# A change to a kernel

A Trainium2 kernel in raw Bass. Each change is traced through the code before it is run; then its result is given, and at the end why.

## The inputs

From the reference program:

~~~python
D_MODEL = 1024
BATCH = 1
SEQ = 256
DEPTH = 1
DEC_BATCH = 8
DEC_SEQ = 16
PAST_LEN = 128
CHUNK = 64
HEAD_DIM = 64
H_A = 8
H_B = 8
D_A = H_A * 2 * HEAD_DIM
D_B = H_B * HEAD_DIM
BAND_CHUNKS = 8
REL_CLIP = 128
Q_BLOCK = 128
SPLITS = [D_A, 2 * D_A, 3 * D_A, 3 * D_A + D_B, 3 * D_A + 2 * D_B, 3 * D_A + 3 * D_B,
          3 * D_A + 3 * D_B + D_MODEL]
N_IN = 3 * D_A + 3 * D_B + 2 * D_MODEL
N_EXPERTS = 64
TOP_K = 8
N_GROUP = 8
TOPK_GROUP = 4
D_EXPERT = 256
ROUTED_SCALE = 2.5
EXPERT_BLOCK = 256
ALPHA = (2 * DEPTH) ** 0.25
BETA = (8 * DEPTH) ** -0.25
LN_EPS = 1e-5
NEG = -1e30
kernel_name = "streaming_diffattn_chunkband_moe_step"
~~~

The reference program's inputs, by name, type and shape:

~~~text
x_prompt: float32 [1, 256, 1024]
x_sample: float32 [8, 16, 1024]
cache_k_diff: float32 [1, 8, 128, 8, 2, 64]
cache_v_diff: float32 [1, 8, 128, 8, 128]
cache_k_band: float32 [1, 8, 128, 8, 64]
cache_v_band: float32 [1, 8, 128, 8, 64]
c_prompt: float32 [1, 1024]
c_sample: float32 [8, 1024]
w_ada: float32 [1, 1024, 6144]
b_ada: float32 [1, 6144]
w_in: float32 [1, 1024, 6656]
b_in: float32 [1, 6656]
lambda_q1: float32 [1, 64]
lambda_k1: float32 [1, 64]
lambda_q2: float32 [1, 64]
lambda_k2: float32 [1, 64]
subln_g: float32 [1, 128]
rel_bias: float32 [1, 8, 257]
p_a: float32 [1, 1024, 1024]
p_b: float32 [1, 512, 1024]
w_out: float32 [1, 1024, 1024]
ln1_g: float32 [1, 1024]
ln1_b: float32 [1, 1024]
w_router: float32 [1, 1024, 64]
e_bias: float32 [1, 64]
w1: float32 [1, 64, 1024, 256]
w3: float32 [1, 64, 1024, 256]
w2: float32 [1, 64, 256, 1024]
ws1: float32 [1, 1024, 256]
ws3: float32 [1, 1024, 256]
ws2: float32 [1, 256, 1024]
ln2_g: float32 [1, 1024]
ln2_b: float32 [1, 1024]
~~~

## The kernel

This version passes the check below. Parts that the changes do not touch are left out, as marked.

~~~python
from contextlib import ExitStack
import concourse.bass as bass
import concourse.mybir as mybir
import numpy as np
ALU = mybir.AluOpType
ACT = mybir.ActivationFunctionType
AX = mybir.AxisListType
F32 = mybir.dt.float32
F16 = mybir.dt.float16
I32 = mybir.dt.int32
U32 = mybir.dt.uint32
F32R = mybir.dt.float32r
P = 128
D = 1024
KD = D // P
SEQ, NSEQ, NF, PAST = 256, 8, 16, 128
NC = 1 + NSEQ
NT = 3
TOK = NT * P
CHUNK = 64
HD = 64
HA = HB = 8
DA, DB = HA * 2 * HD, HB * HD
NU = 12
CLIP = 128
N_IN = 3 * DA + 3 * DB + 2 * D
CW = 512
E, TOPK, NG, TOPG, F = 64, 8, 8, 4, 256
# ... lines 29 to 31 left out
XB = E + (TOK * TOPK - E * (BASE + 1)) // SLOTS
NBLK = PAIRS + XB
# ... lines 34 to 37 left out
SM = HD ** -0.5
# ... lines 39 to 63 left out
def make_link(eng, sem):
    count = [0]
    def link(ins):
        count[0] += 1
        ins.then_inc(sem, 1)
        eng.wait_ge(sem, count[0])
# ... lines 70 to 73 left out
def condition_and_project(nc, t, constants):
    PS = t.PS
    with ExitStack() as ctx:
        sb = lambda n, s, d=F32: ctx.enter_context(nc.sbuf_tensor(n, s, d))
        sem = t.phase_semaphore
        NM = 2 * D // CW
        ORDER = (2, 0, 3, 1)
        spare = t.alibi_p[:, :, :].rearrange("p h x -> p (h x)")
        mod_T = spare[:, 0:NM * P].rearrange("p (c n) -> p c n", c=NM)
        mod_c = spare[:, NM * P:2 * NM * P].rearrange("p (c n) -> p c n", c=NM)
        c_rows = spare[0:NC, 2 * NM * P:2 * NM * P + D]
        bias_c = t.obT[:, :, :].rearrange("p k q -> p (k q)")[:, 0:NM * P].rearrange("p (c n) -> p c n", c=NM)
        nT, cT, u_hi, u_lo, w_hi, w_lo = t.hT, t.cT, t.u_hi, t.u_lo, t.w_hi, t.w_lo
        ln = layer_norm_state(t, sb, sem, "_1")
        c_in, bias_in, x_in = sem("c_in"), sem("bias_in"), [sem(f"x_in{n}") for n in range(NT)]
        ada_in = [sem(f"ada_in{i}") for i in range(2 * NM)]
        flat = [x[:, :, :].rearrange("p a b -> p (a b)") for x in (t.qT, t.kT, t.V)]
        ada = [x[:, 4 * CW * h:4 * CW * h + 4 * CW] for x in flat for h in range(2)]
        ada += [x[:, :, :].rearrange("p a b -> p (a b)")[:, 0:4 * CW] for x in (t.oaT, t.band_p)]
        ada = [x.rearrange("p (k n) -> p k n", k=4) for x in ada]
        silu_done, ct_mm, ct_zero, ct_done = sem("silu_done"), sem("ct_mm"), sem("ct_zero"), sem("ct_done")
        n_done, nt_mm, nt_ev = sem("n_done"), sem("nt_mm"), sem("nt_ev")
        ada_mm, ada_ev, modt_mm, modt_ev = sem("ada_mm"), sem("ada_ev"), sem("modt_mm"), sem("modt_ev")
        u_done, ut_hi, ut_lo = sem("u_done"), sem("ut_hi"), sem("ut_lo")
        cond_step = sem("cond_dve")
        keys = t.X[:, :, :].rearrange("p n d -> p (n d)").rearrange("p (a n d) -> p a n d", a=2, n=NT)
        b_col = sb("b_col", [P, NU])
        lent = t.hT[:, :, :].rearrange("p k q -> p (k q)")
        b_row = lent[:, 0:2 * CW].rearrange("p (i n) -> p i n", i=2)
        gate = lent[:, 2 * CW:4 * CW].rearrange("p (i n) -> p i n", i=2)
        b_q = lent[:, 4 * CW:4 * CW + 2 * P].rearrange("p (i n) -> p i n", i=2)
        mod_q = lent[:, 5 * CW:5 * CW + 2 * P].rearrange("p (i n) -> p i n", i=2)
        win_in = [sem(f"win_in{i}") for i in range(2)]
        wada = (t.oaT[:, :, :].rearrange("p k q -> p (k q)").rearrange("p (k n) -> p k n", n=CW),
                t.obT[:, :, :].rearrange("p k q -> p (k q)")[:, 0:2 * CW].rearrange("p (k n) -> p k n", n=CW))
        A0, NA = 2 * D // CW, 4 * D // CW
# ... lines 110 to 116 stand in the diff
        z_mm, z_ev_act, z_ev_dve = sem("z_mm"), sem("z_ev_act"), sem("z_ev_dve")
        kt_mm, kt_ev, v_out = sem("kt_mm"), sem("kt_ev"), sem("v_out")
        k_out = [sem(f"k_out{i}") for i in range(2)]
        NCH = N_IN // CW
        RC = [c for c in range(NCH) if c not in QC]
        KEYS = list(KC)
        FLIPS = 6
        jobs = [(c, i) for c in range(NCH) for i in range(4 if c in QC else NT)]
        of_chunk = [[n for n, j in enumerate(jobs) if j[0] == c] for c in range(NCH)]
        act_jobs = [n for n, (c, _) in enumerate(jobs) if c in QC]
        dve_jobs = [n for n, (c, _) in enumerate(jobs) if c not in QC]
        block = ctx.enter_context(nc.Block())
        def half_used(eng, i):
            if i % 2:
                eng.wait_ge(z_mm, of_chunk[i // 2][-1] + 1)
            else:
                eng.wait_ge(half0_mm, i // 2 + 1)
        @block.sync
        def _(sp):
            def load_w(i):
                if i < 2 * NCH:
                    if i >= 2:
                        sp.wait_ge(lo_done, i - 1)
                    sp.dma_start(t.raw[:, i % 2], half_of(t.w_in, i)).then_inc(win_in[i % 2], 16)
            def load_ada(idx):
                for h in range(2):
                    sp.dma_start(ada[2 * idx + h], half_of(t.w_ada, 2 * ORDER[idx] + h)).then_inc(ada_in[2 * idx + h], 16)
            def load_late_ada(c):
                if c:
# ... lines 146 to 164 left out
            with nc.allow_non_contiguous_dma(reason="128 x 12 bias values, one column each"):
                for u0, c0, n in ((0, 0, 8), (8, 3 * DA, 4)):
                    sp.dma_start(b_col[:, u0:u0 + n], t.b_in[0, c0:c0 + P * n].rearrange("(u p) -> p u", p=P)).then_inc(bin_in, 16)
# ... lines 168 to 172 left out
            for c in range(1, NCH):
                if c == 2:
                    constants.sync_late(sp, t.band_p)
# ... lines 176 to 214 left out
        def _(pe):
# ... lines 216 to 226 left out
            def turn_mod(idx):
# ... lines 228 to 230 left out
                pe.transpose(PS[:, 6 + idx % 2, 0:P], mod_c[:, idx], t.ident[:, :]).then_inc(modt_mm, 1)
            def transpose_keys(c):
                for i in range(NT):
# ... lines 234 to 237 left out
                    for m in range(4):
                        mm = pe.transpose(PS[:, 6 + n % 2, P * m:P * m + P], keys[:, KEYS.index(c) % 2, i, P * m:P * m + P], t.ident[:, :])
                    mm.then_inc(kt_mm, 1)
            def project(n, h):
                c, i = jobs[n]
                g = 2 * c + h
                if n >= 5 and h == 0:
                    o = n - 5
                    if o in act_jobs:
                        pe.wait_ge(z_ev_act, act_jobs.index(o) + 1)
                    else:
                        pe.wait_ge(z_ev_dve, dve_jobs.index(o) + 1)
                for k in range(4):
                    K = 4 * h + k
                    for part, (u_part, w_part) in enumerate(((0, 0), (0, 1), (1, 0))):
                        w = w_lo[:, g % 2, k] if w_part else w_hi[:, g % 2, k]
                        start, stop = K + part == 0, K == KD - 1 and part == 2
                        if c in QC:
                            u = u_lo[:, :, K] if u_part else u_hi[:, K].rearrange("p (n q) -> p n q", n=NT)
                            mm = pe.matmul(PS[:, n % 5, 0:TOK].rearrange("p (n q) -> p n q", n=NT), w[:, P * i:P * i + P], u, start=start, stop=stop)
# ... lines 258 to 266 left out
            for k in range(KD):
                mm = pe.transpose(PS[:, 0, NC * k:NC * k + NC], c_rows[:, P * k:P * k + P], t.ident[0:NC, 0:NC])
            mm.then_inc(ct_mm, 1)
            pe.wait_ge(ct_done, 1)
            for n in range(6):
# ... lines 272 to 275 left out
                for k in range(4):
                    mm = pe.transpose(PS[:, n % 4, P * k:P * k + P], t.X[:, tile, P * (4 * half + k):P * (4 * half + k) + P], t.ident[:, :])
# ... lines 278 to 292 left out
            for c in range(NCH):
# ... lines 294 to 299 left out
                if c == FLIPS:
                    pe.wait_ge(kt_ev, 2 * NT)
                    constants.tensor(pe, t.band_p)
# ... lines 303 to 314 left out
        def _(act):
            k_done = [0]
            def hi_part(i):
                if i < 2 * NCH:
                    act.wait_ge(win_in[i % 2], 16 * (i // 2 + 1))
                    if i >= 2:
                        half_used(act, i - 2)
                    act.copy(w_hi[:, i % 2].rearrange("p k n -> p (k n)"), t.raw[:, i % 2].rearrange("p k n -> p (k n)")).then_inc(hi_done, 1)
            def turn_keys(c):
                for i in range(NT):
                    k_done[0] += 1
                    act.wait_ge(kt_mm, k_done[0])
                    u0 = KC[c] // P
                    act.copy(t.kT[:, u0:u0 + 4, P * i:P * i + P],
                             PS[:, 6 + (k_done[0] - 1) % 2].rearrange("p (u q) -> p u q", u=4)).then_inc(kt_ev, 1)
            for n in range(2):
                act.dma_start(t.X[:, n], t.x_prompt[0, P * n:P * n + P]).then_inc(x_in[n], 16)
            act.dma_start(t.X[:, 2], t.x_sample.rearrange("b s d -> (b s) d")).then_inc(x_in[2], 16)
            act.wait_ge(c_in, 32)
            act.activation(c_rows[:, :], c_rows[:, :], ACT.Silu).then_inc(silu_done, 1)
            for j in range(4):
                src = t.b_ada.rearrange("l (c j n) -> l j c n", j=4, n=P)[:, j, 0:NM]
                act.dma_start(bias_c[32 * j:32 * j + 32], src.to_broadcast([32, NM, P])).then_inc(bias_in, 16)
            for n in range(6):
                tile, half = n // 2, n % 2
                act.wait_ge(nt_mm, n + 1)
                act.copy(nT[:, 4 * half:4 * half + 4, P * tile:P * tile + P],
                         PS[:, n % 4].rearrange("p (k q) -> p k q", k=4)).then_inc(nt_ev, 1)
            for half in range(2):
                hi_part(half)
# ... lines 345 to 351 stand in the diff
                hi_part(2 * c + 2)
                if c == 0:
                    constants.scalar(act)
                for n in of_chunk[c]:
                    i = jobs[n][1]
# ... lines 357 to 363 stand in the diff
                        act.activation(gate[:, m % 2], gate[:, m % 2], ACT.Sigmoid).then_inc(g_sig, 1)
                        act.wait_ge(g_sig, m + 1)
                        act.dma_start(t.gates[c - GC[0], P * i:P * i + P], gate[:, m % 2]).then_inc(g_out[m % 2], 16)
                if c - 1 in KC:
                    turn_keys(c - 1)
            for i in range(2):
                act.wait_ge(g_out[i], 16 * NT * len(GC) // 2)
        @block.vector
        def _(dve):
            link = make_link(dve, cond_step)
            def lo_part(i):
                if i < 2 * NCH:
                    dve.wait_ge(hi_done, i + 1)
                    dve.tensor_tensor(w_lo[:, i % 2], t.raw[:, i % 2], w_hi[:, i % 2].bitcast(F32), ALU.subtract).then_inc(lo_done, 1)
            def mod_rows(idx):
                dve.wait_ge(ada_mm, idx + 1)
                dve.tensor_tensor(mod_c[:, idx], PS[:, 4 + idx % 2, 0:P], bias_c[:, ORDER[idx]], ALU.add).then_inc(ada_ev, 1)
            def mod_columns(idx):
                dve.wait_ge(modt_mm, idx + 1)
                dve.tensor_scalar(mod_T[:, idx], PS[:, 6 + idx % 2, 0:P], 0.0 if idx % 2 else 1.0, None, ALU.add).then_inc(modt_ev, 1)
                dve.wait_ge(modt_ev, idx + 1)
            def modulate(half):
                ks = slice(4 * half, 4 * half + 4)
                samples = nT[:, ks, 2 * P:3 * P].rearrange("p k (b q) -> p k b q", q=NF)
                each = [mod_T[:, 2 * half + i].rearrange("p (j r) -> p j r", j=4)[:, :, 1:NC].unsqueeze(3).to_broadcast([P, 4, NSEQ, NF])
                        for i in range(2)]
                link(dve.tensor_tensor(samples, samples, each[0], ALU.mult))
                dve.tensor_tensor(samples, samples, each[1], ALU.add)
                for j in range(4):
                    prompt = nT[:, 4 * half + j, 0:2 * P]
                    ins = dve.tensor_scalar(prompt, prompt, mod_T[:, 2 * half, 32 * j:32 * j + 1],
                                            mod_T[:, 2 * half + 1, 32 * j:32 * j + 1], ALU.mult, ALU.add)
                    if j % 2:
                        ins.then_inc(u_done, 1)
                for m in range(2 * half, 2 * half + 2):
                    dve.wait_ge(ut_hi, m + 1)
                    by_tile = lambda x: x[:, 2 * m:2 * m + 2].rearrange("p k (n q) -> p n k q", n=NT)
                    dve.tensor_tensor(u_lo[:, :, 2 * m:2 * m + 2], by_tile(nT), by_tile(u_hi).bitcast(F32), ALU.subtract).then_inc(ut_lo, 1)
            def late_mod(c):
                if c < NA:
                    dve.wait_ge(ada2_mm, c + 1)
                    if c >= 2:
                        dve.wait_ge(mod_out[c % 2], 64 * (c // 2))
                    dve.tensor_tensor(mod_q[:, c % 2], PS[:, 5, 0:P], b_q[:, c % 2], ALU.add).then_inc(ada2_ev, 1)
            dve.memset(cT[:, :, :], 0.0).then_inc(ct_zero, 1)
            dve.wait_ge(ct_zero, 1)
            dve.wait_ge(ct_mm, 1)
            dve.tensor_copy(cT[:, :, 0:NC], PS[:, 0, 0:KD * NC].rearrange("p (k r) -> p k r", k=KD)).then_inc(ct_done, 1)
            for n in range(NT):
                dve.wait_ge(x_in[n], 16)
                layer_norm(dve, link, ln, t.X[:, n], t.X[:, n])
                dve.sem_inc(n_done, 1)
            dve.wait_ge(bias_in, 64)
            dve.wait_ge(nt_ev, 6)
            for half in range(2):
                mod_rows(2 * half)
                lo_part(half)
                mod_columns(2 * half)
                mod_rows(2 * half + 1)
                mod_columns(2 * half + 1)
                modulate(half)
            for c in range(NCH):
                if c:
# ... lines 427 to 432 stand in the diff
                if c == FLIPS:
                    constants.vector_late(dve)
                if c in QC:
                    continue
                b = RC.index(c)
                dve.wait_ge(brow_in[b % 2], 16 * (b // 2 + 1))
                if c == KEYS[0]:
                    dve.wait_ge(constants.rev_out, 16)
                for n in of_chunk[c]:
                    i = jobs[n][1]
                    dve.wait_ge(z_mm, n + 1)
                    if c in GC:
                        m = NT * (c - GC[0]) + i
                        if m >= 2:
                            dve.wait_ge(g_out[m % 2], 16 * (m // 2))
                        dve.tensor_tensor(gate[:, m % 2], PS[:, n % 5], b_row[:, b % 2], ALU.add).then_inc(g_add, 1)
                        dve.wait_ge(g_add, m + 1)
                        dve.sem_inc(z_ev_dve, 1)
                        continue
                    if c == KEYS[2] and i == 0:
                        dve.wait_ge(k_out[0], 48)
                    dst = keys[:, KEYS.index(c) % 2, i] if c in KC else t.V[:, i, VC[c]:VC[c] + CW]
                    dve.tensor_tensor(dst, PS[:, n % 5], b_row[:, b % 2], ALU.add).then_inc(z_ev_dve, 1)
def attention_constants(t, sb, sb_early):
    sem = t.phase_semaphore
    NR = 3 * CLIP
    fall_s = sb("fall_s", [P, PAST + NF])
    flip, flip16 = sb("flip", [P, P]), sb("flip16", [P, P])
# ... lines 461 to 475 left out
    PS = t.PS
# ... lines 477 to 508 left out
    def scalar(act):
        act.wait_ge(lamd_done, 1)
        act.activation(lame[:, :], lamd[:, :], ACT.Exp).then_inc(lame_done, 1)
    def vector_early(dve):
        link = make_link(dve, dve_step)
# ... lines 514 to 516 left out
        dve.tensor_reduce(lamd[:, :], lamp[:, :, :], AX.X, ALU.add).then_inc(lamd_done, 1)
# ... lines 518 to 521 left out
        dve.tensor_copy(flip[:, :], t.ident[:, ::-1])
        dve.tensor_copy(flip16[:, :].rearrange("p (h q) -> p h q", q=NF),
                        t.ident[:, :].rearrange("p (h q) -> p h q", q=NF)[:, :, ::-1]).then_inc(flip_done, 1)
# ... lines 525 to 528 left out
        for h in range(HA):
            dve.tensor_scalar(t.alibi_p[:, h], df[:, :], -2.0 ** -(h + 1), None, ALU.mult)
# ... lines 531 to 538 left out
        for g in range(2):
            dve.tensor_scalar(t.sbias[:, g], xn[:, :], slope[:, g:g + 1], None, ALU.mult)
# ... lines 541 to 543 left out
        idv = t.ident[:, :].rearrange("p (i j q) -> p i j q", i=4, j=2)
# ... lines 545 to 548 left out
    def vector_late(dve):
        for n in range(5):
            dve.wait_ge(flip_mm, n + 1)
            if n < 4:
                ins = dve.tensor_copy(t.band_p[:, 2 * n:2 * n + 2].rearrange("p h x -> p (h x)"), PS[:, 6 + n % 2])
            else:
                ins = dve.tensor_copy(t.sbias[:, 2], PS[:, 6, 0:PAST + NF])
            ins.then_inc(flip_ev, 1)
        dve.wait_ge(flip_ev, 5)
        dve.memset(t.band_p[0:CHUNK, :, 192:256], -1e30)
# ... lines 559 to 567 left out
def attention_prompt(nc, t):
    PS = t.PS
    GR = [(tile, g) for tile in range(2) for g in range(6)]
    with ExitStack() as ctx:
        sb = lambda n, s, d=F32: ctx.enter_context(nc.sbuf_tensor(n, s, d))
        sem = t.phase_semaphore
        L = sb("L", [P, 2, 2, 2, 256])
        mx = sb("mx", [P, 2, 4])
        lsum = sb("lsum", [P, 2, 4])
        A = sb("A", [P, 2, 4, 256])
        AT = sb("AT", [P, 2, 8, P])
        O = sb("O", [P, 2, DA])
        OBt = sb("OBt", [P, 2, DB])
        sq = sb("sq", [P, DA])
        ss = sb("ss", [P, HA])
        sc_mm, lg_done, exp_done, a_done = sem("sc_mm"), sem("lg_done"), sem("exp_done"), sem("a_done")
        at_mm, at_ev, pv_mm, o_done, o_norm, ot_mm, ot_ev = (sem(x) for x in
            ("at_mm", "at_ev", "pv_mm", "o_done", "o_norm", "ot_mm", "ot_ev"))
        dve_step = sem("prompt_dve")
        ms_done, rms_done = sem("ms_done"), sem("rms_done")
        block = ctx.enter_context(nc.Block())
        def heads(g, j, hh):
            return (slice(64 * j, 64 * j + 64), 2 * g + hh)
        @block.sync
        def _(sp):
            for b in range(2):
                load_key_cache(sp, t, b)
        @block.gpsimd
        def _(pool):
            for tile in range(2):
                pool.wait_ge(ms_done, tile + 1)
                pool.tensor_tensor(ss[:, :], ss[:, :], t.power[:, 0:HA], ALU.pow).then_inc(rms_done, 1)
        nmat = lambda tile, g: (2 if g < 4 else 4) * (tile + 1)
        @block.tensor
        def _(pe):
# ... lines 603 to 615 stand in the diff
                pe.wait_ge(a_done, n + 1)
                if n >= 1:
                    pe.wait_ge(at_ev, n)
                for m in range(nmat(tile, g)):
                    hd, st = m // (tile + 1), m % (tile + 1)
                    mm = pe.transpose(PS[:, 2 + m // 4, P * (m % 4):P * (m % 4) + P], A[:, n % 2, hd, P * st:P * st + P], t.ident[:, :])
                mm.then_inc(at_mm, 1)
            def values(n):
                tile, g = GR[n]
                pe.wait_ge(at_ev, n + 1)
                if n >= 1:
                    pe.wait_ge(o_done, n)
                for hd in range(2 if g < 4 else 4):
                    for st in range(tile + 1):
                        if g < 4:
                            v = t.V[:, st, P * (2 * g + hd):P * (2 * g + hd) + P]
                            o = PS[:, 4, P * hd:P * hd + P]
                        else:
                            h = 4 * (g - 4) + hd
                            v = t.V[:, st, DA + HD * h:DA + HD * h + HD]
                            o = PS[:, 4, HD * hd:HD * hd + HD]
                        mm = pe.matmul(o, AT[:, n % 2, hd * (tile + 1) + st], v, start=st == 0, stop=st == tile)
                mm.then_inc(pv_mm, 1)
            def turn_out(tile):
                for n, b in enumerate((0, 1, 2) if tile == 0 else (2, 0, 1)):
                    if b == 2:
                        pe.wait_ge(o_done, 6 * tile + 6)
                    else:
                        pe.wait_ge(o_norm, tile + 1)
                    if tile == 0 and n:
                        pe.wait_ge(ot_ev, n)
                    if tile == 1 and n == 0:
                        pe.wait_ge(ot_ev, 3)
                    for m in range(4):
                        src = O[:, tile, P * (4 * b + m):P * (4 * b + m) + P] if b < 2 else OBt[:, tile, P * m:P * m + P]
                        mm = pe.transpose(PS[:, 5 + n * tile, P * m:P * m + P], src, t.ident[:, :])
                    mm.then_inc(ot_mm, 1)
            scores(0)
            for n in range(len(GR) + 2):
                if n + 1 < len(GR):
                    scores(n + 1)
                if 1 <= n <= len(GR):
                    turn(n - 1)
                if n >= 2:
                    values(n - 2)
                if n == 12:
                    turn_out(0)
            turn_out(1)
        @block.vector
        def _(dve):
# ... lines 666 to 682 stand in the diff
                S = P * (tile + 1)
                dve.wait_ge(exp_done, n + 1)
                link(dve.reciprocal(lsum[:, n % 2], lsum[:, n % 2]))
                if n >= 2:
                    dve.wait_ge(at_mm, n - 1)
                if g < 4:
                    link(dve.tensor_scalar(lsum[:, n % 2, 2:4], lsum[:, n % 2, 2:4], t.neg_lam[:, 0:1], None, ALU.mult))
                    for hh in range(2):
                        link(dve.tensor_scalar(A[:, n % 2, hh, 0:S], L[:, n % 2, 0, hh, 0:S], lsum[:, n % 2, hh:hh + 1], None, ALU.mult))
                        ins = dve.scalar_tensor_tensor(A[:, n % 2, hh, 0:S], L[:, n % 2, 1, hh, 0:S], lsum[:, n % 2, 2 + hh:3 + hh],
                                                       A[:, n % 2, hh, 0:S], ALU.mult, ALU.add)
                        if hh == 0:
                            link(ins)
                else:
                    for m in range(4):
                        ins = dve.tensor_scalar(A[:, n % 2, m, 0:S], L[:, n % 2, m % 2, m // 2, 0:S],
                                                lsum[:, n % 2, 2 * (m % 2) + m // 2:2 * (m % 2) + m // 2 + 1], None, ALU.mult)
                ins.then_inc(a_done, 1)
            def squares(tile):
                dve.wait_ge(o_done, 6 * tile + 4)
                link(dve.tensor_tensor(sq[:, :], O[:, tile], O[:, tile], ALU.mult))
                link(dve.tensor_reduce(ss[:, :], sq[:, :].rearrange("p (h e) -> p h e", h=HA), AX.X, ALU.add))
                dve.tensor_scalar(ss[:, :], ss[:, :], 1.0 / P, EPS, ALU.mult, ALU.add).then_inc(ms_done, 1)
            def normalise(tile):
                dve.wait_ge(rms_done, tile + 1)
                o3 = O[:, tile].rearrange("p (h e) -> p h e", h=HA)
                link(dve.tensor_tensor(o3, o3, ss[:, :].unsqueeze(2).to_broadcast([P, HA, P]), ALU.mult))
                dve.wait_ge(o_done, 6 * tile + 6)
                dve.tensor_tensor(o3, o3, t.sub_g[:, :].unsqueeze(1).to_broadcast([P, HA, P]), ALU.mult).then_inc(o_norm, 1)
            for n in range(len(GR) + 1):
                if n < len(GR):
                    logits(n)
                if n >= 1:
                    weights(n - 1)
                if n == 8:
                    squares(0)
                if n == 10:
                    normalise(0)
            squares(1)
            normalise(1)
        @block.scalar
        def _(act):
            def out_turned(tile):
                for n, b in enumerate((0, 1, 2) if tile == 0 else (2, 0, 1)):
                    act.wait_ge(ot_mm, 3 * tile + n + 1)
                    dst = t.oaT[:, 4 * b:4 * b + 4] if b < 2 else t.obT[:, :]
                    act.copy(dst[:, :, P * tile:P * tile + P], PS[:, 5 + n * tile].rearrange("p (k q) -> p k q", k=4)).then_inc(ot_ev, 1)
            for n in range(len(GR) + 2):
                if n < len(GR):
# ... lines 732 to 741 stand in the diff
                    tile, g = GR[n - 1]
                    act.wait_ge(at_mm, n)
                    if n >= 3:
                        act.wait_ge(pv_mm, n - 2)
                    m = nmat(tile, g)
                    act.copy(AT[:, (n - 1) % 2, 0:m].rearrange("p m q -> p (m q)"),
                             PS[:, 2:4].rearrange("p b x -> p (b x)")[:, 0:P * m]).then_inc(at_ev, 1)
                if n >= 2:
                    tile, g = GR[n - 2]
                    act.wait_ge(pv_mm, n - 1)
                    dst = O[:, tile, 256 * g:256 * g + 256] if g < 4 else OBt[:, tile, 256 * (g - 4):256 * (g - 4) + 256]
                    act.copy(dst, PS[:, 4, 0:256]).then_inc(o_done, 1)
                if n == 12:
                    out_turned(0)
            out_turned(1)
def attention_sample(nc, t):
    PS = t.PS
    SW = PAST + NF
    with ExitStack() as ctx:
        sb = lambda n, s, d=F32: ctx.enter_context(nc.sbuf_tensor(n, s, d))
        sem = t.phase_semaphore
        kc, kcache_in = t.kc, t.kcache_in
        vc = sb("vc", [P, 2, NU, P])
        kcT = sb("kcT", [P, NU, P])
        qbd = sb("qbd", [P, 2, NU, 32])
        Ls = sb("Ls", [P, 2, 3, SW])
        Pn = sb("Pn", [P, 2, 3, P])
        mxs = sb("mxs", [P, 2, 3])
# ... lines 770 to 801 left out
        def _(pe):
            def turn_cache(b, groups=range(3)):
                pe.wait_ge(kcache_in[b % 2], 32 * (b // 2 + 1))
                for g in groups:
# ... lines 806 to 808 left out
                    for i in range(4):
                        mm = pe.transpose(PS[:, n % 2, P * i:P * i + P], kc[:, b % 2, 4 * g + i], t.ident[:, :])
                    mm.then_inc(kct_mm, 1)
            def scores(b):
# ... lines 813 to 816 left out
                for g in range(3):
                    for i in range(4):
                        u = 4 * g + i
                        rows = slice(32 * i, 32 * i + 32)
                        pe.matmul(PS[rows, 2 + 4 * (b % 2), SW * g:SW * g + PAST], qbd[:, b % 2, u], kcT[:, u], start=True, stop=True)
                        mm = pe.matmul(PS[rows, 2 + 4 * (b % 2), SW * g + PAST:SW * g + SW], qbd[:, b % 2, u],
                                       t.kT[:, u, 256 + NF * b:256 + NF * b + NF], start=True, stop=True)
                mm.then_inc(ssc_mm, 1)
            def turn_p(b):
# ... lines 826 to 828 left out
                for m in range(6):
                    src = Ls[:, b % 2, m // 2, 0:PAST] if m % 2 == 0 else Pn[:, b % 2, m // 2]
                    mm = pe.transpose(PS[:, 3 + m // 4, P * (m % 4):P * (m % 4) + P], src, t.ident[:, :])
# ... lines 832 to 857 left out
            for n in range(2):
                for i in range(4):
                    mm = pe.transpose(PS[:, n, P * i:P * i + P], Os[:, 2, 4 * n + i], t.ident[:, :])
# ... lines 861 to 868 left out
            for n in range(2):
                for i in range(4):
                    mm = pe.transpose(PS[:, n, P * i:P * i + P], On[:, 4 * n + i], t.ident[:, :])
                mm.then_inc(sot_mm, 1)
        @block.scalar
        def _(act):
# ... lines 875 to 881 left out
            def exponents(b):
                act.wait_ge(slg_done, b + 1)
                for g in range(3):
                    r = Ls[:, b % 2, g]
                    ins = act.activation(r, r, ACT.Exp, bias=mxs[:, b % 2, g:g + 1], accum_out=sums[:, b % 2, g:g + 1])
                ins.then_inc(sexp_done, 1)
# ... lines 888 to 899 left out
            for n in range(2):
                act.wait_ge(sot_mm, n + 1)
                ob = t.obT[:, :, 256 + 64 * n:320 + 64 * n].rearrange("p i (b q) -> p b i q", q=NF)
                src = PS[:, n].rearrange("p (b i j q) -> p b i j q", b=4, i=4, j=2)
                for b in range(4):
                    for j in range(2):
                        rows = slice(64 * j, 64 * j + 64)
                        ins = act.copy(ob[rows, b], src[rows, b, :, j])
                ins.then_inc(sot_ev, 1)
            for n in range(2):
                act.wait_ge(join_mm, n + 1)
                act.copy(On[:, 4 * n:4 * n + 4].rearrange("p b e -> p (b e)"), PS[:, 2 + n]).then_inc(join_ev, 1)
            for n in range(2):
                act.wait_ge(sot_mm, 3 + n)
                act.copy(t.oaT[:, :, 256 + 64 * n:320 + 64 * n].rearrange("p u (b q) -> p u b q", q=NF),
                         PS[:, n].rearrange("p (b u q) -> p u b q", b=4, u=HA))
        @block.vector
        def _(dve):
            link = make_link(dve, dve_step)
            link(dve.memset(qbd[:, :, :, :], 0.0))
            link(dve.memset(Pn[:, :, :, :], 0.0))
            def queries(b):
                if b >= 2:
                    dve.wait_ge(ssc_mm, b - 1)
                for j in range(2):
                    rows = slice(64 * j, 64 * j + 64)
                    ins = dve.tensor_copy(qbd[rows, b % 2, :, NF * j:NF * j + NF], t.qT[rows, :, 256 + NF * b:256 + NF * b + NF])
                ins.then_inc(q_done, 1)
            def logits(b):
                r = Ls[:, b % 2]
                dve.wait_ge(ssc_mm, b + 1)
# ... lines 931 to 938 stand in the diff
            queries(1)
            logits(0)
            for b in range(NSEQ):
                dve.wait_ge(sexp_done, b + 1)
                dve.tensor_copy(Pn[:, b % 2, :, NF * b:NF * b + NF], Ls[:, b % 2, :, PAST:SW]).then_inc(pn_done, 1)
                link(dve.reciprocal(sums[:, b % 2], sums[:, b % 2]))
                if b + 1 < NSEQ:
                    logits(b + 1)
                if b + 2 < NSEQ:
                    queries(b + 2)
                dve.wait_ge(spv_mm, b + 1)
                dve.tensor_tensor(Os[:, :, b], PS[:, 5, 0:3 * P].rearrange("p (g e) -> p g e", g=3),
                                  sums[:, b % 2].unsqueeze(2).to_broadcast([P, 3, P]), ALU.mult).then_inc(os_done, 1)
            dve.wait_ge(join_ev, 2)
            link(dve.tensor_tensor(sqs[:, :, :], On[:, :, :], On[:, :, :], ALU.mult))
            link(dve.tensor_reduce(sss[:, :], sqs[:, :, :], AX.X, ALU.add))
            dve.tensor_scalar(sss[:, :], sss[:, :], 1.0 / P, EPS, ALU.mult, ALU.add).then_inc(sms_done, 1)
            dve.wait_ge(srms_done, 1)
            link(dve.tensor_tensor(On[:, :, :], On[:, :, :], sss[:, :].unsqueeze(2).to_broadcast([P, NSEQ, P]), ALU.mult))
            dve.tensor_tensor(On[:, :, :], On[:, :, :], t.sub_g[:, :].unsqueeze(1).to_broadcast([P, NSEQ, P]),
                              ALU.mult).then_inc(on_done, 1)
def projection_out(nc, t):
    PS = t.PS
    with ExitStack() as ctx:
        sb = lambda n, s, d=F32: ctx.enter_context(nc.sbuf_tensor(n, s, d))
        sem = t.phase_semaphore
        M = sb("M", [P, NT, D])
        MT = sb("MT", [P, KD, TOK])
# ... lines 967 to 988 left out
        def _(sp):
# ... lines 990 to 1001 left out
            for n in range(2):
                sp.dma_start(t.X[:, n], t.x_prompt[0, P * n:P * n + P]).then_inc(vec_in, 16)
            sp.dma_start(t.X[:, 2], t.x_sample.rearrange("b s d -> (b s) d")).then_inc(vec_in, 16)
# ... lines 1005 to 1025 left out
        def _(pe):
# ... lines 1027 to 1040 left out
            def turn(n):
                pe.wait_ge(m_ev, NT + 1 + n)
                for half in range(2):
# ... lines 1044 to 1046 left out
                    for k in range(4):
                        mm = pe.transpose(PS[:, 4 + j % 2, P * k:P * k + P], M[:, n, P * (4 * half + k):P * (4 * half + k) + P], t.ident[:, :])
# ... lines 1049 to 1061 left out
            def turn_u2(n):
                pe.wait_ge(u2_done, n + 1)
                for half in range(2):
# ... lines 1065 to 1067 left out
                    for k in range(4):
                        mm = pe.transpose(PS[:, 4 + j % 2, P * k:P * k + P], U2[:, n, P * (4 * half + k):P * (4 * half + k) + P], t.ident[:, :])
# ... lines 1070 to 1119 left out
        def _(dve):
# ... lines 1121 to 1148 left out
            for n in range(NT):
                dve.wait_ge(y_mm, n + 1)
                dve.wait_ge(mt_mm, 2 * n + 2)
                m, x = M[:, n], t.X[:, n]
# ... lines 1153 to 1169 left out
        mm = pe.matmul(t.PS[:, SHARED_B[n]], t.hT[:, k, P * n:P * n + P], t.router.ws13[:, k].rearrange("p j n -> p (j n)"),
                       start=k == 0, stop=k == KD - 1)
# ... lines 1172 to 1196 left out
def routing(nc, t):
    PS = t.PS
    with ExitStack() as ctx:
        sb = lambda n, s, d=F32: ctx.enter_context(nc.sbuf_tensor(n, s, d))
        sem = t.phase_semaphore
# ... lines 1202 to 1214 left out
        ck, rows = sb("ck", [P, NT, TOPK]), sb("rows", [P, NT, TOPK], I32)
        si, ci = sb("si", [P, NT, TOPK], I32), sb("ci", [P, NT, TOPK], I32)
        sf, cf = sb("sf", [P, NT, TOPK]), sb("cf", [P, NT, TOPK])
        SL, CB = sb("SL", [P, 2, TOPK, P]), sb("CB", [P, 2, TOPK, NBLK])
# ... lines 1219 to 1234 left out
        def _(pe):
# ... lines 1236 to 1241 left out
            def shared_down(n):
# ... lines 1243 to 1245 left out
                for j in range(2):
                    mm = pe.transpose(PS[:, 6, P * j:P * j + P], sh_h[:, n, P * j:P * j + P], t.ident[:, :])
# ... lines 1248 to 1274 left out
        def _(act):
# ... lines 1276 to 1280 left out
            for n in range(NT):
# ... lines 1282 to 1286 left out
                for c in range(2):
                    ins = act.copy(t.acc[:, n, CW * c:CW * c + CW], PS[:, 4 + 3 * c])
                ins.then_inc(sy_ev, 1)
        @block.vector
        def _(dve):
# ... lines 1292 to 1297 left out
            def choose(first, last):
# ... lines 1299 to 1302 left out
                for n in range(first, last):
                    for g in range(NG):
                        ins = dve.max(g8[:, n, g], bi[:, n, 8 * g:8 * g + 8])
                link(ins)
# ... lines 1307 to 1314 left out
                link(dve.tensor_reduce(gm[:, tiles], c, AX.X, ALU.add))
                link(dve.tensor_tensor(c, other, mine, ALU.is_gt))
                link(dve.tensor_reduce(gn[:, tiles], c, AX.X, ALU.add))
# ... lines 1318 to 1322 left out
                for n in range(first, last):
                    ins = dve.max(t8[:, n], bi[:, n])
                link(ins)
                for n in range(first, last):
                    ins = dve.max_index(i8[:, n], t8[:, n], bi[:, n])
                link(ins)
                link(dve.tensor_copy(i8f[:, tiles], i8[:, tiles]))
                for n in range(first, last):
                    ins = dve.tensor_tensor(oh[:, n], r.at_place[:, :].unsqueeze(1).to_broadcast([P, TOPK, E]),
                                            i8f[:, n].unsqueeze(2).to_broadcast([P, TOPK, E]), ALU.is_equal)
                link(ins)
                for n in range(first, last):
                    with nc.allow_low_precision("a count of at most one"):
                        dve.tensor_reduce(mask[:, n], oh[:, n].rearrange("p k e -> p e k"), AX.X, ALU.add).then_inc(mask_done, 1)
            def weights():
                dve.wait_ge(r.placed_done, NT)
                for n in range(NT):
                    ins = dve.tensor_tensor(tmp[:, n], oh[:, n], r.sc_placed[:, n].unsqueeze(1).to_broadcast([P, TOPK, E]), ALU.mult)
                link(ins)
                link(dve.tensor_reduce(t.wts[:, :, :].rearrange("p n k -> p (n k)"), tmp.rearrange("p n k e -> p (n k) e"), AX.X, ALU.add))
                link(dve.tensor_reduce(wsum[:, :], t.wts[:, :, :], AX.X, ALU.add))
# ... lines 1344 to 1353 left out
            for m in range(1, (TOK - BASE + SLOTS - 1) // SLOTS):
# ... lines 1355 to 1365 left out
            for n in range(NT):
                ins = dve.tensor_tensor(tmp[:, n], oh[:, n], code[:, n].unsqueeze(1).to_broadcast([P, TOPK, E]), ALU.mult)
            link(ins)
            flat = lambda x: x[:, :, :].rearrange("p n k -> p (n k)")
            link(dve.tensor_reduce(flat(ck), tmp.rearrange("p n k e -> p (n k) e"), AX.X, ALU.add))
            link(dve.tensor_copy(flat(rows), flat(ck)))
            dve.tensor_scalar(flat(si), flat(rows), SLOTS - 1, None, ALU.bitwise_and)
            link(dve.tensor_scalar(flat(ci), flat(rows), 6, None, ALU.logical_shift_right))
            dve.tensor_copy(flat(sf), flat(si))
            link(dve.tensor_copy(flat(cf), flat(ci)))
            for n in range(NT):
# ... lines 1377 to 1380 left out
                for k in range(TOPK):
                    ins = dve.tensor_scalar(CB[:, n % 2, k], io[:, 0:NBLK], cf[:, n, k:k + 1], r.at[:, n, k:k + 1], ALU.is_equal, ALU.mult)
                ins.then_inc(code_done, 1)
# ... lines 1384 to 1394 left out
def experts(nc, t):
    PS = t.PS
    XT_B, UP_B, HT_B, Y_B, XH_B, XY_B = 0, 1, 4, 5, 6, 7
    with ExitStack() as ctx:
        sb = lambda n, s, d=F32: ctx.enter_context(nc.sbuf_tensor(n, s, d))
        sem = t.phase_semaphore
# ... lines 1401 to 1419 left out
        OWN = (2, 2, 3)
# ... lines 1421 to 1451 left out
        def _(sp):
# ... lines 1453 to 1473 left out
            rows = t.y_dram.rearrange("(t k h) d -> t k (h d)", k=TOPK, h=2)
            for n in range(NT):
                for k in (0, 3, 1, 4, 2, 5, 6, 7) if OWN[n] == 3 else (2, 0, 3, 1, 4, 5, 6, 7):
                    sp.dma_start(G[n][:, k], rows[P * n:P * n + P, k]).then_inc(row_in[n][k], 16)
# ... lines 1478 to 1485 left out
        def _(pool):
            def fetch(dst, places, done):
                pool.indirect_dma_start(dst, None, t.h_dram, bass.IndirectOffsetOnAxis(ap=places, axis=0),
                                        bounds_check=TOK - 1, oob_is_err=False).then_inc(done, 16)
# ... lines 1490 to 1499 left out
            def step(g):
# ... lines 1501 to 1506 left out
                pool.indirect_dma_start(t.y_dram, bass.IndirectOffsetOnAxis(ap=dxo[:, 0:1], axis=0), Yo[:, :], None,
                                        bounds_check=TOK * TOPK * 2 - 1, oob_is_err=False).then_inc(o_out, 16)
            def body(n, i, it, fixed):
# ... lines 1510 to 1520 left out
                pool.indirect_dma_start(t.y_dram, bass.IndirectOffsetOnAxis(ap=dx[:, i:i + 1], axis=0), Y[:, i], None,
                                        bounds_check=TOK * TOPK * 2 - 1, oob_is_err=False).then_inc(y_out[i], 16)
# ... lines 1523 to 1537 left out
        def _(pe):
            def turn(n, i, it):
# ... lines 1540 to 1542 left out
                for k in range(KD):
                    mm = pe.transpose(PS[:, XT_B, SLOTS * k:SLOTS * k + SLOTS], XG[:, i, P * k:P * k + P], t.ident[0:SLOTS, 0:SLOTS])
# ... lines 1545 to 1556 left out
            def turn_extra():
                for k in range(KD):
                    mm = pe.transpose(PS[:, 3, SLOTS * k:SLOTS * k + SLOTS], XGo[:, P * k:P * k + P], t.ident[0:SLOTS, 0:SLOTS])
                mm.then_inc(o_xt, 1)
            def extra_block(slot, it):
                def step(g):
# ... lines 1563 to 1573 left out
                    for j in range(2):
                        mm = pe.transpose(PS[:, HT_B, SLOTS * j:SLOTS * j + SLOTS], hido[:, P * j:P * j + P], t.ident[0:SLOTS, 0:SLOTS])
# ... lines 1576 to 1585 left out
            def body(n, i, it, fixed):
# ... lines 1587 to 1595 left out
                for j in range(2):
                    mm = pe.transpose(PS[:, HT_B, SLOTS * j:SLOTS * j + SLOTS], hid[:, i, P * j:P * j + P], t.ident[0:SLOTS, 0:SLOTS])
# ... lines 1598 to 1653 left out
        def _(dve):
# ... lines 1655 to 1682 left out
            for n in range(NT):
                for k in range(OWN[n], TOPK):
                    ins = dve.tensor_scalar(diag[n][:, k - OWN[n]], t.ident[:, :], t.wts[:, n, k:k + 1], None, ALU.mult)
            ins.then_inc(diag_done, 1)
            for n in range(NT):
                a = t.acc[:, n]
                link(dve.tensor_tensor(a, a, vec[:, n // 2], ALU.mult))
                link(dve.scalar_tensor_tensor(a, t.X[:, n], ALPHA, a, ALU.mult, ALU.add))
# ... lines 1691 to 1732 left out
def streaming_layer(nc, a, o):
# ... lines 1734 to 1760 left out
    t.gates = nc.dram_tensor("gates", (len(GC), TOK, CW), F32, kind="Internal").ap()
    t.h_dram = nc.dram_tensor("h_rows", (TOK, D), F32, kind="Internal").ap()
    t.y_dram = nc.dram_tensor("expert_rows", (TOK * TOPK * 2, CW), F32, kind="Internal").ap()
    with ExitStack() as ctx:
        t.PS = ctx.enter_context(nc.psum_tensor("PS", [P, 8, CW], F32))
# ... lines 1766 to 1770 left out
        t.ident = scoped(ctx, "ident", [P, P])
        t.X = scoped(ctx, "X", [P, NT, D])
        t.wr = scoped(ctx, "wr", [P, KD, E])
        t.hT = scoped(ctx, "hT", [P, KD, TOK])
# ... lines 1775 to 1786 left out
        def build_identity(pool):
            pool.memset(t.power[:, :], -0.5)
            pool.memset(t.ident[:, :], 0.0).then_inc(t.ident_done, 1)
            pool.wait_ge(t.ident_done, 1)
            pool.affine_select(out=t.ident[:, :], in_=t.ident[:, :], compare_op=ALU.not_equal, fill=1.0, base=0,
# ... lines 1792 to 1804 left out
        t.oaT = scoped(ctx, "oaT", [P, HA, TOK])
        t.obT = scoped(ctx, "obT", [P, 4, TOK])
        if True:
            with ExitStack() as attention:
                t.qT = scoped(attention, "qT", [P, NU, TOK])
                t.kT = scoped(attention, "kT", [P, NU, TOK])
                t.V = scoped(attention, "V", [P, NT, DA + DB])
                t.alibi_p = scoped(attention, "alibi_p", [P, HA, 256])
                t.band_p = scoped(attention, "band_p", [P, HB, 256])
                t.sbias = scoped(attention, "sbias", [P, 3, PAST + NF])
# ... lines 1815 to 1817 left out
                with ExitStack() as scope:
                    t.raw = scoped(scope, "raw", [P, 2, 4, CW])
                    t.u_hi = scoped(scope, "u_hi", [P, KD, TOK], F32R)
# ... lines 1821 to 1823 left out
                    x_words, taken = t.X[:, :, :].rearrange("p n d -> p (n d)"), [0]
# ... lines 1825 to 1865 left out
~~~

## The check

Each version is built for the chip and then run in the instruction-level simulator with its race detector on. The run must end, and the outputs must be finite and agree with the reference within bounds. A version can fail by a data race, a semaphore race, a deadlock, NaN or inf, wrong values, a read of memory that it has not written, or a refusal by the build. The simulator fills memory that was never written with NaN and refuses most reads of bytes that still belong to an earlier tile. The race detector takes semaphore waits and drains, with what follows from them, as order. Queue order serves between TensorE's matmuls and transposes, except in the row-tile case below; on another engine it does not order a compute instruction's write after an earlier compute instruction's read, whatever the distance. It also counts as data races, when nothing orders them, two engines on one PSUM bank and 32-partition quadrant, reads included; two matmuls from different row tiles of one tiling mode into one bank and quadrant; and two Pool instructions in which different Q7 cores both read or both write the same 16 partitions, the cores being counted from each operand's start partition. A wait on an engine's compute instruction covers its earlier compute instructions. Most reads of SBUF or PSUM bytes last written under another tensor's name are refused, padding included.

## Change 1, to the kernel above

~~~diff
--- before.py
+++ after.py
@@ -110,7 +110,7 @@
         ada2_in, ada2_mm, ada2_ev = sem("ada2_in"), sem("ada2_mm"), sem("ada2_ev")
         mod_out = [sem(f"mod2_out{i}") for i in range(2)]
         brow_in = [sem(f"brow_in{i}") for i in range(2)]
-        bin_in = sem("bin_in")
+        bin_in, bias_scaled = sem("bin_in"), sem("bias_scaled")
         g_add, g_sig = sem("g_add"), sem("g_sig")
         g_out = [sem(f"g_out{i}") for i in range(2)]
         hi_done, lo_done, half0_mm = sem("hi_done"), sem("lo_done"), sem("half0_mm")
@@ -345,7 +345,7 @@
                 for m in range(2 * half, 2 * half + 2):
                     act.wait_ge(u_done, m + 1)
                     act.copy(u_hi[:, 2 * m:2 * m + 2], nT[:, 2 * m:2 * m + 2]).then_inc(ut_hi, 1)
-            act.wait_ge(bin_in, 32)
+            act.wait_ge(bias_scaled, 1)
             for c in range(NCH):
                 if c:
                     hi_part(2 * c + 1)
@@ -357,7 +357,7 @@
                     if c in QC:
                         act.wait_ge(z_mm, n + 1)
                         u = QC[c] + i
-                        act.activation(t.qT[:, u], PS[:, n % 5, 0:TOK], ACT.Identity, bias=b_col[:, u:u + 1]).then_inc(z_ev_act, 1)
+                        act.activation(t.qT[:, u], PS[:, n % 5, 0:TOK], ACT.Identity, bias=b_col[:, u:u + 1], scale=SM).then_inc(z_ev_act, 1)
                     if c in GC:
                         m = NT * (c - GC[0]) + i
                         act.wait_ge(g_add, m + 1)
@@ -427,6 +427,8 @@
                     lo_part(2 * c + 1)
                 lo_part(2 * c + 2)
                 if c == 0:
+                    dve.wait_ge(bin_in, 32)
+                    dve.tensor_scalar(b_col[:, :], b_col[:, :], SM, None, ALU.mult).then_inc(bias_scaled, 1)
                     constants.vector_early(dve)
                 else:
                     late_mod(c - 1)
@@ -603,13 +605,18 @@
             def scores(n):
                 tile, g = GR[n]
                 S = P * (tile + 1)
+                x0 = P * (1 - tile)
                 if n >= 2:
-                    pe.wait_ge(lg_done, n - 1)
+                    pe.wait_ge(exp_done, n - 1)
+                for j in range(2):
+                    bias = t.alibi_p[:, 2 * g:2 * g + 2, x0:256] if g < 4 else \
+                        t.band_p[:, :, x0:256].rearrange("p (u j) x -> p u j x", j=2)[:, 2 * (g - 4):2 * (g - 4) + 2, j]
+                    pe.matmul(PS[:, 6 * (n % 2) + j].rearrange("p (h x) -> p h x", h=2)[:, :, 0:S], t.ident[:, :], bias, start=True, stop=False)
                 for hh in range(2):
                     for j in range(2):
                         rows, u = heads(g, j, hh)
                         mm = pe.matmul(PS[:, 6 * (n % 2) + j, 256 * hh:256 * hh + S], t.qT[rows, u, P * tile:P * tile + P],
-                                       t.kT[rows, u, 0:S], start=True, stop=True)
+                                       t.kT[rows, u, 0:S], start=False, stop=True)
                 mm.then_inc(sc_mm, 1)
             def turn(n):
                 tile, g = GR[n]
@@ -666,17 +673,12 @@
             link = make_link(dve, dve_step)
             def logits(n):
                 tile, g = GR[n]
-                S, x0 = P * (tile + 1), P * (1 - tile)
+                S = P * (tile + 1)
                 dve.wait_ge(sc_mm, n + 1)
                 if n >= 2:
-                    dve.wait_ge(a_done, n - 1)
-                for j in range(2):
-                    bias = t.alibi_p[:, 2 * g:2 * g + 2, x0:256] if g < 4 else \
-                        t.band_p[:, :, x0:256].rearrange("p (u j) x -> p u j x", j=2)[:, 2 * (g - 4):2 * (g - 4) + 2, j]
-                    ins = dve.scalar_tensor_tensor(L[:, n % 2, j, :, 0:S], PS[:, 6 * (n % 2) + j].rearrange("p (h x) -> p h x", h=2)[:, :, 0:S],
-                                                   SM, bias, ALU.mult, ALU.add)
-                    link(ins)
-                link(dve.tensor_reduce(mx[:, n % 2], L[:, n % 2, :, :, 0:S], AX.X, ALU.max))
+                    dve.wait_ge(exp_done, n - 1)
+                b0 = 6 * (n % 2)
+                link(dve.tensor_reduce(mx[:, n % 2], PS[:, b0:b0 + 2].rearrange("p j (h x) -> p (j h) x", h=2)[:, :, 0:S], AX.X, ALU.max))
                 dve.tensor_scalar(mx[:, n % 2], mx[:, n % 2], -1.0, None, ALU.mult).then_inc(lg_done, 1)
             def weights(n):
                 tile, g = GR[n]
@@ -732,10 +734,12 @@
                     tile, g = GR[n]
                     S = P * (tile + 1)
                     act.wait_ge(lg_done, n + 1)
+                    if n >= 2:
+                        act.wait_ge(a_done, n - 1)
                     for j in range(2):
                         for hh in range(2):
                             r = L[:, n % 2, j, hh, 0:S]
-                            ins = act.activation(r, r, ACT.Exp, bias=mx[:, n % 2, 2 * j + hh:2 * j + hh + 1],
+                            ins = act.activation(r, PS[:, 6 * (n % 2) + j, 256 * hh:256 * hh + S], ACT.Exp, bias=mx[:, n % 2, 2 * j + hh:2 * j + hh + 1],
                                                  accum_out=lsum[:, n % 2, 2 * j + hh:2 * j + hh + 1])
                     ins.then_inc(exp_done, 1)
                 if 1 <= n <= len(GR):
@@ -931,8 +935,8 @@
                 if b >= 2:
                     dve.wait_ge(pt_mm, b - 1)
                     link(dve.memset(Pn[:, b % 2, :, NF * (b - 2):NF * (b - 2) + NF], 0.0))
-                link(dve.scalar_tensor_tensor(r.rearrange("p g s -> p (g s)"), PS[:, 2 + 4 * (b % 2), 0:3 * SW], SM,
-                                              t.sbias[:, :, :].rearrange("p g s -> p (g s)"), ALU.mult, ALU.add))
+                link(dve.tensor_tensor(r.rearrange("p g s -> p (g s)"), PS[:, 2 + 4 * (b % 2), 0:3 * SW],
+                                       t.sbias[:, :, :].rearrange("p g s -> p (g s)"), ALU.add))
                 link(dve.tensor_reduce(mxs[:, b % 2], r, AX.X, ALU.max))
                 dve.tensor_scalar(mxs[:, b % 2], mxs[:, b % 2], -1.0, None, ALU.mult).then_inc(slg_done, 1)
             queries(0)
~~~

### Trace

**Step 1. Hunks in order.**
- Line 113: a new semaphore `bias_scaled` beside `bin_in`.
- Line 348, ScalarE: before the chunk loop, `act.wait_ge(bin_in, 32)` becomes `act.wait_ge(bias_scaled, 1)`.
- Line 360, ScalarE: the evacuation into `t.qT` gains `scale=SM`, still with bias `b_col[:, u:u+1]`.
- Lines 427 to 432, VectorE: inside `if c == 0:`, a wait for `bin_in` 32 and an in-place `tensor_scalar` on `b_col` ([128, 12]) that increments `bias_scaled`.
- Prompt `scores`, TensorE: waits `exp_done` instead of `lg_done`. Two identity matmuls put the bias in bank `6 * (n % 2) + j` with `start=True`, then the score matmuls use `start=False`.
- Prompt `logits`, VectorE: the two `scalar_tensor_tensor` instructions go; the `a_done` wait becomes `exp_done`; the maximum reads PSUM banks b0 and b0+1.
- Prompt exponent, ScalarE: reads PSUM, writes `L`, and gains the `a_done` wait.
- Sample `logits`, VectorE: `scalar_tensor_tensor` with SM becomes a `tensor_tensor` add.

**Step 2. Who gives `bias_scaled`, and what stands before it on VectorE?**
NCH = N_IN // CW = (3·1024 + 3·512 + 2·1024) / 512 = 6656 / 512 = 13, so `i < 2 * NCH` means i < 26.

After the `for half in range(2)` setup, VectorE enters the loop at c = 0. `if c:` skips `lo_part(1)`. Next comes `lo_part(2 * c + 2)` = `lo_part(2)`, and only then the `if c == 0:` body with the new increment.

`lo_part(2)` begins with `dve.wait_ge(hi_done, i + 1)`, which is `hi_done >= 3`. A wait on the VectorE queue stops everything behind it, so the scaling waits for `hi_done` 3.

**Step 3. Who gives the third `hi_done`?**
`hi_part(i)` on ScalarE increments `hi_done` once. The setup loop calls `hi_part(half)` for half = 0 and 1, giving 2. The lines after it wait for `u_done`, copy `u_hi` and increment `ut_hi`; none touches `hi_done`.

Then stands `act.wait_ge(bias_scaled, 1)`, before `for c in range(NCH):`. The next `hi_part` is `hi_part(2 * c + 2)` = `hi_part(2)` inside c = 0, behind that wait.

**Step 4. Can anything break the ring?**
ScalarE: wait `bias_scaled >= 1`, then `hi_part(2)`, then `hi_done` = 3.
VectorE: wait `hi_done >= 3`, then the scaling, then `bias_scaled` = 1.

Is a line omitted between those that could add an earlier `hi_part`? The printed text runs from `hi_part(half)` straight into the hunk's `for m in range(2 * half, 2 * half + 2)`, and from the new wait to `hi_part(2 * c + 2)`, without a gap. On VectorE the hunk follows `if c:` directly.

Could `hi_done` reach 3 otherwise? The helper gives it from the copy into `w_hi` alone, and no other printed line increments it. `bias_scaled` is a new name whose sole increment is the scaling. The old wait was for `bin_in`, given by two DMAs of 16 each on the sync queue (u0 = 0 and 8), with no VectorE partner; it therefore closed no ring. The replacement does.

**Step 5. Do the engines reach those two waits at all?**
In setup VectorE runs `lo_part(0)` (needs `hi_done` 1) and `lo_part(1)` (needs 2), both given by ScalarE's setup. `modulate(half)` gives `u_done` to 2 and then 4; ScalarE answers with `ut_hi` to 2 and 4. Each half finishes, and ScalarE arrives at `bias_scaled` with `hi_done` = 2. VectorE arrives at `hi_done >= 3`. Both stand there for ever on every schedule.

**Step 6. Arithmetic of the scaling.**
The activation computes func(scale·in + bias), so q = SM·z + SM·b, which matches the former SM·(z + b). `b_col` serves the `qT` evacuation, and SM = 0.125 is a power of two. `tensor_scalar` with an immediate on SBUF fp32 is legal. The sample phase reads `t.qT` through `qbd`, so dropping SM there agrees too.

**Step 7. Prompt bank accumulation.**
For tile 0, S = 128 and x0 = 128; for tile 1, S = 256 and x0 = 0. Is a sum lost to a second clear in the bank? The bias matmul with `start=True` clears the bank's bits and sets those of both h column ranges; the two score matmuls in that bank have `start=False` and add at columns 256·hh to 256·hh+S. The "PSUM — Partial Sum Buffer" page of the Trainium skill says a matmul without the first flag adds where the bit is set. No sum is lost to a second clear. The identity rows span 128 partitions and the scores 64, and each bank j sees one 64-row tile only, so two row tiles of one mode do not meet there.

**Step 8. Prompt waits.**
Removed: PE's `lg_done` and VectorE's `a_done`. For n = 2, PE rewrites banks 0 and 1 after `exp_done` 1; that exponent waited for `lg_done` 1, so both readers are finished. `mx[:, 0]` is rewritten after `exp_done` 1. `L[:, 0]` is rewritten by ScalarE after `a_done` 1, which `weights(0)` gives in VectorE's trip 1 before `logits(2)`; no ring forms. At the last group, n = 11, ScalarE reads banks 6 and 7, and `turn_out(1)` starts behind `o_done` 12, later than that read.

**Step 9. Operand legality.**
The reduction view "p j (h x) -> p (j h) x" has j step 512 and h step 256 with two h values, so it merges to four rows of step 256; the result has four columns in the order 2j+h, as the exponent indexes. A VectorE instruction with one PSUM input is allowed, and the sample add also has one PSUM input. No refusal appears here.

**Step 10. Weighing.**
The scaled bias has the right value. The ring of Steps 2 to 5 is met in the projection phase, before attention, and on every schedule: `hi_done` stays at 2 and `bias_scaled` at 0. The forecast is a deadlock.

Verdict before the run: it deadlocks (chance of passing: 2 in 100).

### Result

The version deadlocked.

~~~text
DeadlockException: Deadlock detected!
simulate(): machine quiescent with 52 timeline(s) still parked — deadlock:
  core 0 I-1926: parked on SemWait { wait: SyncWait { sync_type: semaphore, id: 162, ant_name: Some("bias_scaled"), wait_mode: sem_ge_imm, wait_value: Some(1), wait_reg: None }, receive_overhead_ns: 4 }
  core 0 I-2182: parked on SemWait { wait: SyncWait { sync_type: semaphore, id: 167, ant_name: Some("hi_done"), wait_mode: sem_ge_imm, wait_value: Some(3), wait_reg: None }, receive_overhead_ns: 7 }
  core 0 I-220: parked on SemWait { wait: SyncWait { sync_type: semaphore, id: 156, ant_name: Some("ada2_ev"), wait_mode: sem_ge_imm, wait_value: Some(1), wait_reg: None }, receive_overhead_ns: 8 }
[cut]
~~~

## Why change 1 failed

Another version passed the same check. Against the failing version:

~~~diff
--- before.py
+++ after.py
@@ -345,13 +345,13 @@
                 for m in range(2 * half, 2 * half + 2):
                     act.wait_ge(u_done, m + 1)
                     act.copy(u_hi[:, 2 * m:2 * m + 2], nT[:, 2 * m:2 * m + 2]).then_inc(ut_hi, 1)
-            act.wait_ge(bias_scaled, 1)
             for c in range(NCH):
                 if c:
                     hi_part(2 * c + 1)
                 hi_part(2 * c + 2)
                 if c == 0:
                     constants.scalar(act)
+                    act.wait_ge(bias_scaled, 1)
                 for n in of_chunk[c]:
                     i = jobs[n][1]
                     if c in QC:
@@ -608,15 +608,13 @@
                 x0 = P * (1 - tile)
                 if n >= 2:
                     pe.wait_ge(exp_done, n - 1)
-                for j in range(2):
-                    bias = t.alibi_p[:, 2 * g:2 * g + 2, x0:256] if g < 4 else \
-                        t.band_p[:, :, x0:256].rearrange("p (u j) x -> p u j x", j=2)[:, 2 * (g - 4):2 * (g - 4) + 2, j]
-                    pe.matmul(PS[:, 6 * (n % 2) + j].rearrange("p (h x) -> p h x", h=2)[:, :, 0:S], t.ident[:, :], bias, start=True, stop=False)
                 for hh in range(2):
                     for j in range(2):
                         rows, u = heads(g, j, hh)
-                        mm = pe.matmul(PS[:, 6 * (n % 2) + j, 256 * hh:256 * hh + S], t.qT[rows, u, P * tile:P * tile + P],
-                                       t.kT[rows, u, 0:S], start=False, stop=True)
+                        scored = PS[:, 6 * (n % 2) + j, 256 * hh:256 * hh + S]
+                        bias = t.alibi_p[:, 2 * g + hh, x0:256] if g < 4 else t.band_p[:, 4 * (g - 4) + 2 * hh + j, x0:256]
+                        pe.matmul(scored, t.ident[:, :], bias, start=True, stop=False)
+                        mm = pe.matmul(scored, t.qT[rows, u, P * tile:P * tile + P], t.kT[rows, u, 0:S], start=False, stop=True)
                 mm.then_inc(sc_mm, 1)
             def turn(n):
                 tile, g = GR[n]
~~~

The fault is a ring of waits between ScalarE and VectorE. ScalarE's two setup calls `hi_part(half)` bring `hi_done` to 2. It then stops at `act.wait_ge(bias_scaled, 1)`, placed before `for c in range(NCH):`, while its third increment lies in `hi_part(2 * c + 2)` at c = 0, behind that wait. VectorE at c = 0 first runs `lo_part(2 * c + 2)`, that is `dve.wait_ge(hi_done, i + 1)` with i = 2, so it needs 3. The scaling of `b_col`, the only increment of `bias_scaled`, comes after it. The message shows both ends: I-1926 parked on `bias_scaled` 1 and I-2182 on `hi_done` 3. The wait on `ada2_ev` 1 (I-220) follows, since `late_mod(0)` runs only at c = 1.

The earlier `act.wait_ge(bin_in, 32)` stood in the same place safely, because DMAs feed `bin_in`.

The repair puts the wait after `hi_part(2 * c + 2)` and `constants.scalar(act)`, still ahead of the first use of `b_col`. That cures the ring. `constants.scalar` waits for `lamd_done`, which VectorE gives in `vector_early`, after the scaling, with no wait on ScalarE's new position. The rule comes from the code and the message. A chip would hang too (not run): the Trainium skill's hang page lists an unsatisfiable set of semaphore waits as a cause.

The trace in hindsight. The forecast was right. Steps 2 to 4 decided it: `hi_done` reaches 2 in setup, VectorE needs 3, and the third increment sits behind `bias_scaled`. Recounting confirms NCH = 13, `u_done` and `ut_hi` at 4, banks 6 and 7 at the last group, and `o_done` 12 before `turn_out(1)`. The result settles Step 5: both engines do reach their waits. The attention judgements of Steps 7 to 9 were not exercised by this run. The passing version keeps the waits and the reduction they accept, but it replaces the wide bias matmul of Step 7 with one per score region, so that form remains not run.

To carry over. When a wait on a DMA is replaced by a wait on another engine's new instruction, list everything queued before that instruction and check that none of it needs an increment that stands behind the new wait.
